# A change to a kernel

A Trainium2 kernel in raw Bass. Each change is traced through the code before it is run; then its result is given, and at the end why.

## The inputs

From the reference program:

~~~python
D_MODEL = 1024
BATCH = 1
SEQ = 512
DEPTH = 1
HEAD_DIM = 64
N_FOX_HEADS = 8
N_DIL_HEADS = 8
FOX_WIDTH = N_FOX_HEADS * HEAD_DIM
DIL_WIDTH = N_DIL_HEADS * HEAD_DIM
MIX_WIDTH = FOX_WIDTH + DIL_WIDTH
IN_WIDTH = 3 * FOX_WIDTH + N_FOX_HEADS + 3 * DIL_WIDTH
DILATION_PATTERNS = ((128, 1), (512, 4), (2048, 16))
Q_BLOCK = 128
RMS_EPS = 1e-6
NEG_INF = -1e30
PEER_HEADS = 8
PEER_NKEYS = 128
PEER_EXPERTS = PEER_NKEYS * PEER_NKEYS
PEER_TOPK = 16
PEER_QDIM = 256
PEER_HALF = PEER_QDIM // 2
PEER_CHUNK = 128
N_RET_HEADS = 8
RET_HEAD_DIM = D_MODEL // N_RET_HEADS
RET_WIDTH = N_RET_HEADS * RET_HEAD_DIM
RET_CHUNK = 128
ROPE_BASE = 10000.0
CONV_WIDTH = D_MODEL
CONV_GROUPS = 8
CONV_K = 3
FFN_HIDDEN = -(-8 * D_MODEL // (3 * 256)) * 256
EPS = 1e-6
N_MOD = 6
IN_SPLITS = [RET_WIDTH, RET_WIDTH, RET_WIDTH, RET_WIDTH,
             CONV_WIDTH, CONV_WIDTH, CONV_WIDTH,
             D_MODEL, D_MODEL]
IN_COLS = sum(IN_SPLITS)
_drawn_inputs = setup_inputs
def setup_inputs(seed=0):
    out = dict(first_inputs(seed))
    for name, value in second_inputs(seed + 1).items():
        if name != "x":
            out[name + "_2"] = value
    return out
def setup_inputs(seed=0):
    import zlib
    import numpy as np
    out = dict(_drawn_inputs(seed))
    spreads = {}
    factors = {'b_forget': 23.696,
     'ada_b_2': 3.128,
     'norm_mix_g_2': 8.0,
     'ret_w_out_2': 2.751,
     'norm_ffn_g_2': 64.0,
     'final_norm_g_2': 7.828}
    for name, (base, spread) in spreads.items():
        noise = np.random.default_rng([zlib.crc32(name.encode()), seed]).standard_normal(out[name].shape)
        drawn = base * np.exp(spread * noise) if base else spread * noise
        out[name] = __import__('jax').numpy.asarray(drawn.astype(out[name].dtype))
    for name, factor in factors.items():
        out[name] = (out[name] * factor).astype(out[name].dtype)
    return out
~~~

## The kernel

This version passes the check below. Parts that the changes do not touch are left out, as marked.

~~~python
from contextlib import ExitStack
import numpy as np
import concourse.bass as bass
from concourse import mybir
F32 = mybir.dt.float32
F32R = mybir.dt.float32r
BF16 = mybir.dt.bfloat16
I32 = mybir.dt.int32
U32 = mybir.dt.uint32
ALU = mybir.AluOpType
ACT = mybir.ActivationFunctionType
AX = mybir.AxisListType
T = 512
# ... lines 14 to 16 left out
NW = 4
W_BLOCK1 = 49
W_BLOCK2 = 162
EPS = 1e-6
class Queue:
    def __init__(self, sem):
        self.sem, self.n, self.ops, self.seen = sem, 0, [], {}
    def wait(self, *tokens):
        for t in tokens:
            if t is None:
                continue
            if isinstance(t, list):
                self.wait(*t)
                continue
            sem, value = t
            if self.seen.get(sem.num, 0) < value:
                self.seen[sem.num] = value
                self.ops.append(lambda e, s=sem, v=value: e.wait_ge(s, v))
    def quiet(self, fn, *tokens):
        self.wait(*tokens)
        self.ops.append(fn)
    def do(self, fn, *tokens):
        self.wait(*tokens)
        self.n += 1
        self.ops.append(lambda e: fn(e).then_inc(self.sem, 1))
        return (self.sem, self.n)
# ... lines 43 to 45 left out
class Lane:
    def __init__(self, sem):
        self.sem, self.n = sem, 0
class Slots:
    def __init__(self, bufs):
        self.bufs, self.free, self.i = list(bufs), [[] for _ in bufs], -1
    def take(self):
        assert any(f is not None for f in self.free)
        self.i = (self.i + 1) % len(self.bufs)
        while self.free[self.i] is None:
            self.i = (self.i + 1) % len(self.bufs)
        free, self.free[self.i] = self.free[self.i], None
        return self.i, self.bufs[self.i], free
def build_program(nc, x, wts, ut, vt, skt, small, cst, dmat, augd, pos, adaw, out):
    ctx = ExitStack()
    with ctx:
        def sem(name):
            return ctx.enter_context(nc.semaphore(name))
        base = -(-nc.sbuf_base // 64) * 64
        def at(name, kb, shape, dt):
            return nc.alloc_sbuf_tensor_at(name, shape, dt, offset=base + int(kb * 1024))
        PE, DVE, SC, GP = (Queue(sem(n)) for n in ("s_pe", "s_dve", "s_act", "s_pool"))
        SP = Queue(None)
        lanes = {}
        def dma(name, dst, src, *tokens):
            if name not in lanes:
                lanes[name] = Lane(sem("d_" + name))
            lane = lanes[name]
            if lane.n:
                SP.wait((lane.sem, 16 * lane.n))
            SP.wait(*tokens)
            lane.n += 1
            SP.ops.append(lambda e: e.dma_start(dst, src).then_inc(lane.sem, 16))
            return (lane.sem, 16 * lane.n)
        def copy(dst, src, *tokens, scale=None):
            if scale is None:
                return SC.do(lambda e: e.activation(dst, src, ACT.Copy), *tokens)
            return SC.do(lambda e: e.activation(dst, src, ACT.Copy, scale=scale), *tokens)
        def act(dst, src, func, *tokens, **kw):
            return SC.do(lambda e: e.activation(dst, src, func, **kw), *tokens)
        def tt(dst, a, b, op, *tokens):
            return DVE.do(lambda e: e.tensor_tensor(dst, a, b, op), *tokens)
        def ts(dst, a, s1, s2, op0, op1, *tokens):
            if op1 is None:
                return DVE.do(lambda e: e.tensor_scalar(dst, a, s1, None, op0), *tokens)
            return DVE.do(lambda e: e.tensor_scalar(dst, a, s1, s2, op0, op1), *tokens)
        def stt(dst, a, s, b, op0, op1, *tokens):
            return DVE.do(lambda e: e.scalar_tensor_tensor(out=dst, in0=a, scalar=s, in1=b,
                                                           op0=op0, op1=op1), *tokens)
        def mm(dst, lhs, rhs, start, stop, *tokens, last=False, skip=False):
            def fn(e):
                return e.matmul(dst, lhs, rhs, start=start, stop=stop, skip_group_check=skip)
            return PE.do(fn, *tokens) if last else PE.quiet(fn, *tokens)
        def vcopy(dst, src, *tokens):
            return DVE.do(lambda e: e.tensor_copy(dst, src), *tokens)
        def vset(dst, value, *tokens):
            return DVE.do(lambda e: e.memset(dst, value), *tokens)
        def recip(dst, src, *tokens):
            return DVE.do(lambda e: e.reciprocal(dst, src), *tokens)
        def reduce(dst, src, op, *tokens):
            return DVE.do(lambda e: e.tensor_reduce(dst, src, AX.X, op), *tokens)
        def turned(dst, src, *tokens):
            return PE.do(lambda e: e.transpose(dst, src, ident[:, :]), *tokens)
        def split(H, L, src, *tokens, scale=None):
            a = copy(H, src, *tokens, scale=scale)
            if scale is None:
                return [a, tt(L, src, H.bitcast(F32), ALU.subtract, a, *tokens)]
            return [a, stt(L, src, scale, H.bitcast(F32), ALU.mult, ALU.subtract, a, *tokens)]
# ... lines 114 to 116 left out
        ident = at("ident", 56, [128, 128], F32)
        iota = at("iota", 56.5, [128, 128], F32)
        ones = at("ones", 57, [128, 128], F32)
        identb = at("identb", 57.5, [128, 128], BF16)
        sm = at("sm", 57.75, [128, 144], F32)
        csil = at("csil", 58.3125, [128, 8], F32)
        mod = at("mod", 58.375, [128, 48], F32)
        gmod = at("gmod", 58.5625, [128, 16], F32)
        st = at("st", 58.625, [128, 64], F32)
        invf = at("invf", 58.875, [128, 1], F32)
        XH = at("XH", 60, [128, 8, T], F32R)
        XL = at("XL", 76, [128, 8, T], F32R)
        Tb = Slots([at(f"T{i}", 92 + 2 * i, [128, T], F32) for i in range(7)])
        F = 106
        P = [ctx.enter_context(nc.psum_tensor(f"P{i}", [128, T], F32)) for i in range(8)]
        pfree = [[] for _ in range(8)]
        def take(b):
            free, pfree[b] = pfree[b], None
            assert free is not None, b
            return P[b], free
        class Banks:
            def __init__(self, ids):
                self.ids, self.i = ids, -1
# ... lines 140 to 143 left out
        def everyone():
            now = [(q.sem, q.n) for q in (PE, DVE, SC, GP) if q.n]
            for q in (PE, DVE, SC, GP, SP):
                q.wait(*now)
# ... lines 148 to 151 left out
        state = {"dma": 0, "high": 0, "split": 0, "unit": 0}
# ... lines 153 to 160 left out
        def high_to(n):
            while state["high"] < min(n, len(stream)) and given_back(state["high"]):
                i = state["high"]
                load_to(i + 1)
                high_tok[i] = copy(WH[i % NW][:, :], RAW[i % NRAW][:, :], raw_tok[i], used_tok.get(i - NW))
                state["high"] += 1
        def split_to(n):
            while state["split"] < min(n, len(stream)) and given_back(state["split"]):
                i = state["split"]
                high_to(i + 1)
                s = i % NW
                split_tok[i] = [high_tok[i], tt(WL[s][:, :], RAW[i % NRAW][:, :], WH[s][:, :].bitcast(F32),
# ... lines 173 to 178 stand in the diff
            high_to(i + NW)
            split_to(i + NW - 1)
            assert i in split_tok
            PE.wait(split_tok[i])
            return i, WH[i % NW], WL[i % NW]
# ... lines 184 to 203 left out
        def tile(bank, unit, c, H, L, start, stop, last=False):
# ... lines 205 to 212 left out
        def feature_major(b, H, L, toks):
            bank, free = take(b)
            unit = next_unit()
            PE.wait(free)
            for k in range(8):
                PE.wait(toks[k])
                t = tile(bank, unit, k, H[:, k, :], L[:, k, :], k == 0, k == 7)
                tick()
            return t
        def feature_major_abreast(bs, H, L, toks):
            banks = [take(b) for b in bs]
            units = [next_unit() for _ in bs]
            done = [None] * len(bs)
            for k in range(8):
                PE.wait(toks[k])
                for n, (bank, free) in enumerate(banks):
                    PE.wait(free)
                    done[n] = tile(bank, units[n], k, H[:, k, :], L[:, k, :], k == 0, k == 7)
            return done
        CNT = at("CNT", F + 96, [128, T], F32)
# ... lines 233 to 243 stand in the diff
        d1 = vset(ones[:, :], 1.0)
        vcopy(ident[:, :], CS[:, 0:128], k_c)
        vcopy(identb[:, :], CS[:, 0:128])
        vcopy(iota[:, :], CS[:, 128:256])
        vcopy(CNT[:, :], CS[:, 256:768])
        vcopy(MDB[:, :], CS[:, 768:1280])
        vcopy(MCB[:, :], CS[:, 1280:1792])
        k_k = vcopy(invf[:, :], CS[:, 1792:1793])
        PE.wait(k_k)
        SC.wait(k_k)
        G1, G2, GF, GM, GN, GE = (sm[:, 8 * i:8 * i + 8] for i in range(6))
        ADB = sm[:, 48:96]
# ... lines 256 to 299 stand in the diff
            pend = None
            for k in range(8):
                i, t, f = Tb.take()
                v = last = stt(t[:, :], src[:, k, :], gain[:, k:k + 1], r[:, :], ALU.mult, ALU.mult, s, f, k_s, *more)
                if shift is not None:
                    v = ts(t[:, :], t[:, :], shift[:, k:k + 1], None, ALU.add, None, v)
# ... lines 306 to 308 left out
                def pend(k=k, i=i, t=t, a=a):
                    w = tt(XL[:, k, :], t[:, :], XH[:, k, :].bitcast(F32), ALU.subtract, a)
                    Tb.free[i] = [w]
                    outt.append([a, w])
            pend()
            pfree[b] = [last]
            return outt
        xin_t = [k_x[k // 2] for k in range(8)]
        high_to(NW)
# ... lines 318 to 324 stand in the diff
        cd = nc.dram_tensor("cdram", [2, 4, 8, T], F32, kind="Internal").ap()
        t, *first_qk = feature_major_abreast([1, 2, 3], XH, XL, xtok)
        v = ts(CA[0][:, :], P[1][0:8, :], BF, None, ALU.add, None, t, k_s)
        pfree[1] = [v]
        v2 = stt(CA[1][:, :], CA[0][:, :], -1.0, CA[0][:, :], ALU.mult, ALU.min, v)
        a = act(CA[1][:, :], CA[1][:, :], ACT.Exp, v2)
# ... lines 331 to 343 left out
        for br in range(2):
            for i in range(4):
                cd_tok.append(dma(f"cd{4 * br + i}", cd[br, i], CR[4 * br + i][:, :].bitcast(F32), w3 if br == 0 else w))
# ... lines 347 to 350 left out
        QK = [[at(f"QK{g}{i}", F + 48 + 16 * g + 4 * i, [128, 2, T], F32R) for i in range(4)] for g in range(2)]
        VV = [[at(f"VV{g}{i}", F + 80 + 4 * g + 2 * i, [128, 4, 128], F32R) for i in range(2)] for g in range(2)]
# ... lines 353 to 360 stand in the diff
        def heads_in(g):
            q = QK[g % 2]
# ... lines 363 to 390 left out
        def attend():
            steps = [(g, h, qb) for g in range(8) for h in range(2) for qb in range(4)]
            sb, tr = Banks([2, 3]), Banks([4, 5])
            S, E, N, R, PT = {}, {}, {}, {}, {}
            pt_read = []
            def scores(n):
                g, h, qb = steps[n]
                q = QK[g % 2]
                kw = 128 * (qb + 1)
                b, bank, free = sb.next()
                qs = slice(qb * 128, qb * 128 + 128)
                PE.wait(free, qk_tok[g], fill)
# ... lines 403 to 409 left out
            def soft(n):
                g, h, qb = steps[n]
                kw = 128 * (qb + 1)
# ... lines 413 to 421 left out
            def normal(n):
                g, h, qb = steps[n]
                kw = 128 * (qb + 1)
                i, pbuf, a = E[n]
                c = 4 * (n % 4)
                if g >= 4:
                    a = DVE.do(lambda e: e.tensor_tensor_reduce(
                        out=pbuf[:, 0:kw], in0=pbuf[:, 0:kw], in1=CNT[:, (3 - qb) * 128:T], scale=1.0,
                        scalar=0.0, op0=ALU.mult, op1=ALU.add, accum_out=st[:, c + 2:c + 3]), a)
                v = recip(st[:, c + 3:c + 4], st[:, c + 2:c + 3], a)
                v = ts(pbuf[:, 0:kw], pbuf[:, 0:kw], st[:, c + 3:c + 4], None, ALU.mult, None, v)
                N[n] = (i, pbuf, v)
            def turn(n):
# ... lines 435 to 440 left out
                src = bank[:, 0:128 * (qb + 1)].rearrange("p (k q) -> p k q", q=128)
                R[n] = (b, src, copy(PTH[:, 0:qb + 1, qb * 128:qb * 128 + 128], src, t, pt_read))
            def turn_low(n):
                g, h, qb = steps[n]
                b, src, a = R[n]
# ... lines 446 to 449 left out
            def values(n):
                nonlocal pt_read
                g, h, _ = steps[n]
                bank, free = take(6)
                PE.wait(free, PT[n - 3], PT[n - 2], PT[n - 1], PT[n], v_tok[g])
# ... lines 455 to 463 left out
                rows = slice(64 * h, 64 * h + 64)
                r = split(MH[rows, g, :], ML[rows, g, :], bank[rows, :], t, cd_tok)
                mtok[g] += r
                pfree[6] = r
            ns = len(steps)
            for n in range(ns + 5):
                while n < ns and ready["groups"] <= steps[n][0]:
# ... lines 471 to 487 stand in the diff
            heads_in(g)
        finish_side()
        hT = at("hT", F, [128, 8, T], F32)
        hx = [dma(f"x{j}", hT[:, 2 * j:2 * j + 2, :], xt[:, 2 * j:2 * j + 2, :], mtok) for j in range(4)]
        rms = Rms(4)
        for m in range(8):
# ... lines 494 to 502 stand in the diff
        CSV = at("CSV", F + 56, [128, 4, 8, 16], F32)
        CIX = at("CIX", F + 58, [128, 4, 8, 16], U32)
# ... lines 505 to 516 left out
        def key_scores(hp, qt):
            bank, free = take(6 + hp % 2)
            PE.wait(free, qt, sk)
            ks = slice(hp * 128, hp * 128 + 128)
            for tb in range(4):
                d = bank[:, tb * 128:tb * 128 + 128]
                q = slice(tb * 128, tb * 128 + 128)
                mm(d, QPH[hp % 2][:, q], SKH[:, ks], True, False)
                mm(d, QPH[hp % 2][:, q], SKL[:, ks], False, False)
                t = mm(d, QPL[hp % 2][:, q], SKH[:, ks], False, True, last=tb == 3)
            qfree[hp % 2] = [t]
            a = copy(S[:, hp, :, :], bank[:, :].rearrange("p (b k) -> p b k", b=4), t)
            pfree[6 + hp % 2] = [a]
            stok[hp] = a
# ... lines 531 to 537 left out
        def route():
# ... lines 539 to 544 left out
            for tb in range(4):
                for h in range(8):
                    i, c, f = Tb.take()
                    c = c[:, 0:256]
                    v1 = VAL[:, tb, 2 * h, :].unsqueeze(2).to_broadcast([128, 16, 16])
                    v2 = VAL[:, tb, 2 * h + 1, :].unsqueeze(1).to_broadcast([128, 16, 16])
                    t = tt(c.rearrange("p (a b) -> p a b", a=16), v1, v2, ALU.add,
                           toptok[2 * h, tb], toptok[2 * h + 1, tb], f)
                    t = top16(c, CSV[:, tb, h, :], CIX[:, tb, h, :], t)
                    Tb.free[i] = [t]
                    toptok["c", tb, h] = t
                    yield 6.0
        GR = at("GR", F + 68, [128, 4, 128], F32)
        U1 = at("U1", F + 70, [128, 128], U32)
# ... lines 559 to 570 stand in the diff
        dh = nc.dram_tensor("hdram", [32, 128, 4, T], F32, kind="Internal").ap()
        dg_tok, dh_tok = [], {}
        def gates():
            ittok = []
            for tb in range(4):
                c = CSV[:, tb, :, :]
# ... lines 577 to 585 left out
                for p in range(2):
# ... lines 587 to 591 left out
                    v1 = vcopy(AF[:, :], U1[:, :], v)
                    idv = IDX[:, tb, :, :].rearrange("p (h q) a -> p h q a", q=2)[:, :, p, :]
                    v2 = vcopy(IF[:, :, :], idv)
                    for hh in range(2):
# ... lines 596 to 602 left out
                        v = reduce(IS[:, p, 64 * hh:64 * hh + 64],
                                   D2[:, :].rearrange("p (s a) -> p s a", a=16), ALU.add, v)
                        yield 9.5
                    fin.append(v)
                bank, free = take(6)
                t = None
# ... lines 609 to 650 stand in the diff
                pfree[b] = [a]
                if n % 8 == 7:
# ... lines 653 to 676 stand in the diff
            for q in (PE, DVE, SC, GP):
                q.wait(wq_end)
            yield from gates()
        beside(background())
        hb = Banks([0, 1, 2, 3])
        GI = [at(f"GI{i}", F + 16 + 8 * i, [128, 16, 128], F32) for i in range(2)]
# ... lines 683 to 689 stand in the diff
        a_free = [[], [], []]
        a_ready = {}
        def fetch(g):
            s = g % 2
            gi_tok[g] = [
                dma(f"gi{s}", GI[s][:, :, :], dg[:, :, 4 * g:4 * g + 4, :].rearrange("g p i t -> p g (i t)"),
# ... lines 696 to 710 left out
        for i2 in range(128):
            if i2 == 124:
                finish_side()
                region = [(DVE.sem, DVE.n), (PE.sem, PE.n)]
                SC.wait(region)
                SP.wait(region)
                fetch(0)
            b, bank, free = hb.next()
            unit = next_unit()
            PE.wait(free)
            for k in range(8):
                PE.wait(xtok[k])
# ... lines 723 to 728 left out
            if i2 % 2 == 1:
                tk = dma(f"h{hi}", dh[i2 // 4, :, 2 * (i2 // 2 % 2):2 * (i2 // 2 % 2) + 2, :], hbuf[:, :, :], a)
                HID.free[hi] = [tk]
                dh_tok[i2 // 2] = tk
            if i2 == 126:
                activate(0)
                activate(1)
# ... lines 736 to 741 stand in the diff
                for c in range(6):
                    s = c % 2
                    w = dma(f"aw{s}", AW[s][:, :], adaw[k, :, 1024 * c:1024 * c + 1024], aw_free[s], u_end)
                    dst = ACC[:, 1024 * c:1024 * c + 1024]
                    if k == 0:
                        v = ts(dst, AW[s][:, :], csil[:, 0:1], None, ALU.mult, None, w, k_cs, u_end)
                    else:
                        v = stt(dst, AW[s][:, :], csil[:, k:k + 1], dst, ALU.mult, ALU.add, w, acc_tok[c])
# ... lines 750 to 755 stand in the diff
            unit = next_unit()
            s = i2 % 3
            PE.wait(a_ready[i2])
            ydone = []
            for d in range(8):
                if i2 == 0:
                    banks[d], free = take(d)
                    PE.wait(free)
                ydone.append(tile(banks[d], unit, d, AH[s][:, :], AL[s][:, :], i2 == 0, i2 == 127, last=i2 == 127))
                if i2 > 3:
                    tick()
            a_free[s] = [(PE.sem, PE.n)]
# ... lines 768 to 801 stand in the diff
        QR = [[at(f"QR{i}{j}", F + 64 + 8 * i + 2 * j, [128, T], F32R) for j in range(4)] for i in range(2)]
        offs = [0, 512, 896, 1152, 1280]
        SRH = at("SRH", F + 80, [128, 1280], F32R)
        SRL = at("SRL", F + 85, [128, 1280], F32R)
        COS = at("COS", F + 90, [128, T], F32)
        SIN = at("SIN", F + 92, [128, T], F32)
# ... lines 808 to 814 left out
        for dst, shift in ((SIN, 0.0), (COS, 0.25)):
# ... lines 816 to 829 left out
        Tb.free[ia] = [v]
        Tb.free[ib] = [v]
        qr_free, dm_free, vr_free = [[], []], [[], []], [[], []]
        rtok = [[] for _ in range(8)]
        heads = {}
        def rope(b, H, L, t, free):
            i, u, f = Tb.take()
            j, w, f2 = Tb.take()
            v1 = tt(u[:, :], P[b][:, :], COS[:, :], ALU.mult, t, f, k_cos)
            v2 = tt(w[0:64, :], P[b][64:128, :], SIN[64:128, :], ALU.mult, f2, k_sin)
# ... lines 840 to 846 left out
        def project(h):
            q = QR[h % 2]
            if h == 0:
                tq, tk, tv = feature_major_abreast([0, 1, 7], XH, XL, xtok)
# ... lines 851 to 853 left out
            else:
                tq = feature_major(0, XH, XL, xtok)
                rq = rope(0, q[0], q[1], tq, qr_free[h % 2])
                tk = feature_major(1, XH, XL, xtok)
                rk = rope(1, q[2], q[3], tk, qr_free[h % 2])
                tv = feature_major(0, XH, XL, xtok)
                bv = 0
            i, u, f = Tb.take()
            a = copy(u[:, :], P[bv][:, :], tv, f)
            pfree[bv] = [a]
            t = feature_major(1, XH, XL, xtok)
            bank, free = take(7)
# ... lines 866 to 874 stand in the diff
            kd = dma(f"dm{h % 2}", DM[h % 2][:, :], dmat[:, T * h:T * h + T], dm_free[h % 2])
            heads[h] = (rq + rk, rv, i, sg, a, kd)
        def retain():
# ... lines 878 to 888 stand in the diff
                    rtok[h] = r
                return end
            for h in range(8):
                while h not in heads:
                    yield None
                qk, rv, gi, sg, ga, kd = heads[h]
# ... lines 895 to 922 left out
                PE.wait(free, rv)
                vh, vl = VR[h % 2]
                for kb in range(4):
                    d = bank[:, 128 * kb:T]
                    s = slice(offs[kb], offs[kb + 1])
                    mm(d, vh[:, kb, :], SRH[:, s], kb == 0, False, pts[kb])
                    mm(d, vh[:, kb, :], SRL[:, s], False, False)
# ... lines 930 to 955 stand in the diff
        CH = at("CH", F + 64, [128, 8, T], F32R)
        CL = at("CL", F + 80, [128, 8, T], F32R)
        U = [at(f"UC{i}", F + 96 + 2.0625 * i, [128, 516], F32) for i in range(2)]
        MG = at("MG", F + 16, [128, 8, T], F32)
        mgt = [None] * 8
# ... lines 961 to 972 stand in the diff
                over = [(PE.sem, PE.n), (DVE.sem, DVE.n), (SC.sem, SC.n)]
                DVE.wait(over)
                SC.wait(over)
                uz = [vset(U[i][:, 0:2], 0.0) for i in range(2)]
            u = U[m % 2]
            v = tt(u[:, 2:514], P[bu][:, :], c[:, :], ALU.mult, tu, a, uf[m % 2], uz)
            pfree[bu] = [v]
            v = ts(c[:, :], u[:, 0:512], CW[:, m:m + 1], None, ALU.mult, None, v)
# ... lines 981 to 988 stand in the diff
        def gate(b):
            t = feature_major(b, XH, XL, xtok)
            i, sg, f = Tb.take()
            a = act(sg[:, :], P[b][:, :], ACT.Sigmoid, t, f)
            pfree[b] = [a]
            return i, sg, a
        def merge(m):
            b = 4 * (m % 2)
            ia, sa, aa = gate(b)
            if m == 7:
                ib, sb_, ab = gate(b + 2)
                x_read = [(PE.sem, PE.n)]
# ... lines 1001 to 1003 left out
            v1 = tt(MG[:, m, :], P[b + 1][:, :], sa[:, :], ALU.mult, t, aa)
            pfree[b + 1] = [v1]
            Tb.free[ia] = [v1]
            if m < 7:
                ib, sb_, ab = gate(b + 2)
# ... lines 1009 to 1021 left out
        rms = Rms(4)
        hb = Banks([0, 1, 2, 3])
        for m in range(8):
            b = m % 4
            if m == 0:
                ts3 = feature_major_abreast([0, 1, 2], XH, XL, gtok)
# ... lines 1028 to 1036 stand in the diff
        FHb = at("FHb", F + 60, [128, 11, T], F32R)
        FLb = [at(f"FLb{i}", F + 82 + 2 * i, [128, 1, T], F32R) for i in range(9)]
        ftok = []
# ... lines 1040 to 1046 left out
        for _ in range(2):
# ... lines 1048 to 1054 left out
        sub.free = [Tb.free[i] for i in rest]
        tail = [tl[0][:, :], tl[1][:, :]]
        for m in range(NF):
# ... lines 1058 to 1067 left out
            H, L = fpart(m)
# ... lines 1069 to 1074 left out
        rms = Rms(4)
        for m in range(8):
            bank, free = take(m % 4)
            PE.wait(free)
            for k in range(NF):
                if n % 8 == 0:
                    unit = next_unit()
                H, L = fpart(k)
                PE.wait(ftok[k])
                t = tile(bank, unit, n % 8, H, L, k == 0, k == NF - 1, last=k == NF - 1)
# ... lines 1085 to 1091 stand in the diff
        for k in range(8):
            v = stt(hT[:, k, :], hT[:, k, :], GE[:, k:k + 1], r[:, :], ALU.mult, ALU.mult, s_)
            last.append(dma(f"o{k % 4}", ot[:, k, :], hT[:, k, :], v))
        SP.wait(last)
        block = ctx.enter_context(nc.Block())
        @block.sync
        def _(e):
            SP.play(e)
        @block.tensor
        def _(e):
            PE.play(e)
        @block.vector
        def _(e):
            DVE.play(e)
        @block.scalar
        def _(e):
            SC.play(e)
        @block.gpsimd
        def _(e):
# ... lines 1111 to 1146 left out
    col = lambda m, h: m[:, 128 * h:128 * h + 128]
# ... lines 1148 to 1153 left out
    q, k, v, gr, b, c, u, ga, gb = (w2[:, 1024 * i:1024 * i + 1024] for i in range(9))
# ... lines 1155 to 1172 left out
    small = np.zeros((128, 144), np.float32)
# ... lines 1174 to 1179 left out
    cst, dmat, augd = constants()
# ... lines 1181 to 1192 left out
~~~

## The check

Each version is built for the chip and then run in the instruction-level simulator with its race detector on. The run must end, and the outputs must be finite and agree with the reference within bounds. A version can fail by a data race, a semaphore race, a deadlock, NaN or inf, wrong values, a read of memory that it has not written, or a refusal by the build. The simulator fills memory that was never written with NaN and refuses most reads of bytes that still belong to an earlier tile.

## Change 1, to the kernel above

~~~diff
--- before.py
+++ after.py
@@ -173,6 +173,9 @@
                                                 ALU.subtract, high_tok[i], used_tok.get(i - NW))]
                 load_to(i + NRAW)
                 state["split"] += 1
+        def split_ahead():
+            high_to(state["unit"] + NW)
+            split_to(state["unit"] + NW)
         def next_unit():
             i = state["unit"]
             state["unit"] += 1
@@ -233,11 +236,11 @@
         MDB = at("MDB", F + 98, [128, T], BF16)
         MCB = at("MCB", F + 99, [128, T], BF16)
         CS = at("CS", F + 48, [128, 1793], F32)
-        k_c = dma("c0", CS[:, :], cst)
-        k_s = dma("c1", sm[:, :], small)
         XIN = at("XIN", F, [128, 8, T], F32)
         xt = x.rearrange("(k p) t -> p k t", p=128)
         k_x = [dma(f"x{j}", XIN[:, 2 * j:2 * j + 2, :], xt[:, 2 * j:2 * j + 2, :]) for j in range(4)]
+        k_s = dma("c1", sm[:, :], small)
+        k_c = dma("c0", CS[:, :], cst)
         AD = at("AD", F + 16, [8, 4, T], F32)
         k_ad = dma("c2", AD[:, :, :], augd)
         load_to(NRAW)
@@ -256,44 +259,75 @@
         CW = sm[:, 96:120]
         CV = sm[:, 120:128]
         BF = sm[0:8, 128:129]
-        def root(dst, b, scale, p, *free):
+        def diagonal(b, col, p):
             i, q, f = Tb.take()
             v = []
             for c in range(4):
                 s = slice(128 * c, 128 * c + 128)
                 v.append(DVE.do(lambda e, c=c, s=s: e.tensor_tensor_reduce(
                     out=q[:, s], in0=P[b][:, s], in1=ident[:, :], scale=1.0, scalar=0.0,
-                    op0=ALU.mult, op1=ALU.add, accum_out=st[:, 48 + c:49 + c]), p, f))
+                    op0=ALU.mult, op1=ALU.add, accum_out=st[:, col + c:col + c + 1]), p, f))
             pfree[b] = [v[-1]]
+            return i, q, v
+        def diagonals(q, col, tok):
+            return [ts(q[:, 128 * c:128 * c + 128], ident[:, :], st[:, col + c:col + c + 1], None,
+                       ALU.mult, None, tok) for c in range(4)]
+        def spread(dst, part, *free):
+            i, q, v = part
+            t = mm(P[dst][:, :], ones[:, :], q[:, :], True, True, v, *free, last=True)
+            Tb.free[i] = [t]
+            return t
+        def inverse_root(b, scale, p):
+            i, q, v = diagonal(b, 48, p)
             v = ts(st[:, 52:56], st[:, 48:52], scale, EPS, ALU.mult, ALU.add, v)
             v = recip(st[:, 56:60], st[:, 52:56], v)
             a = act(st[:, 60:64], st[:, 56:60], ACT.Sqrt, v)
-            v = []
-            for c in range(4):
-                v.append(ts(q[:, 128 * c:128 * c + 128], ident[:, :], st[:, 60 + c:61 + c], None, ALU.mult, None, a))
-            t = mm(P[dst][:, :], ones[:, :], q[:, :], True, True, v, *free, last=True)
-            Tb.free[i] = [t]
-            return t
+            return i, q, diagonals(q, 60, a)
         class Rms:
-            def __init__(self, b):
-                self.b, self.k, self.wait = b, 0, None
+            def __init__(self, b, groups=(7, 1), gain=None):
+                self.b, self.groups, self.gain = b, groups, gain
+                self.k, self.n, self.g = 0, 0, 0
+                self.acc, self.new, self.ready = None, None, None
                 self.bank, self.free = take(b)
-            def flush(self):
-                if self.wait:
-                    k, i, sq, a = self.wait
-                    self.p = mm(self.bank[:, :], ones[:, :], sq[:, :], k == 0, k == 7, a, self.free, d1, last=True)
+            def product(self):
+                if self.ready:
+                    i, sq, a = self.ready
+                    self.p = mm(self.bank[:, :], ones[:, :], sq[:, :], self.g == 0,
+                                self.g == len(self.groups) - 1, a, self.free, d1, last=True)
                     Tb.free[i] = [self.p]
-                    self.wait = None
-            def add(self, src, tok):
+                    self.g += 1
+                    self.ready = None
+            def settle(self):
+                if self.new:
+                    i, sq, a = self.new
+                    self.new = None
+                    if self.acc is None:
+                        self.acc = (i, sq, a)
+                    else:
+                        j, acc, b = self.acc
+                        v = tt(acc[:, :], acc[:, :], sq[:, :], ALU.add, a, b)
+                        Tb.free[i] = [v]
+                        self.acc = (j, acc, v)
+                    self.n += 1
+                    if self.n == self.groups[self.k]:
+                        self.ready, self.acc, self.n = self.acc, None, 0
+                        self.k += 1
+            def add(self, k, src, tok):
                 i, sq, sf = Tb.take()
-                a = act(sq[:, :], src, ACT.Square, tok, sf)
-                self.flush()
-                self.wait = (self.k, i, sq, a)
-                self.k += 1
+                kw = {} if self.gain is None else {"scale": self.gain[:, k:k + 1]}
+                a = act(sq[:, :], src, ACT.Square, tok, sf, **kw)
+                self.product()
+                self.settle()
+                self.new = (i, sq, a)
+            def total(self):
+                self.product()
+                self.settle()
+                self.product()
+                return self.p
             def end(self, b):
-                self.flush()
+                part = inverse_root(self.b, 1.0 / 1024, self.total())
                 bank, free = take(b)
-                return bank, root(b, self.b, 1.0 / 1024, self.p, free)
+                return bank, spread(b, part, free)
         def norm_split(src, factor, gain, shift, b, *more):
             r, s = factor
             outt = []
@@ -318,7 +352,7 @@
         split_to(NW - 1)
         rms = Rms(0)
         for k in range(8):
-            rms.add(XIN[:, k, :], xin_t[k])
+            rms.add(k, XIN[:, k, :], xin_t[k])
         xtok = norm_split(XIN, rms.end(1), G1, None, 1)
         CA = [at(f"CA{i}", F + 24 + 2 * i, [8, T], F32) for i in range(4)]
         CR = [at(f"CR{i}", F + 32 + 2 * i, [8, T], F32R) for i in range(8)]
@@ -353,8 +387,9 @@
         fill = []
         for g in range(2):
             for i in range(4):
-                fill.append(vset(QK[g][i][64:128, :, :].bitcast(F32), 0.0, k_k))
-        ones_tok = [vset(QK[g][i][64:68, :, :].bitcast(F32), 1.0, fill) for g in range(2) for i in (0, 2)]
+                fill.append(GP.do(lambda e, q=QK[g][i]: e.memset(q[64:128, :, :].bitcast(F32), 0.0), k_k))
+        ones_tok = [GP.do(lambda e, q=QK[g][i]: e.memset(q[64:68, :, :].bitcast(F32), 1.0), fill)
+                    for g in range(2) for i in (0, 2)]
         mtok = [[] for _ in range(8)]
         qk_tok, v_tok, qk_read, v_read = {}, {}, {}, {}
         ready = {"groups": 0}
@@ -471,17 +506,18 @@
                     yield None
                 if 0 <= n - 4 < ns:
                     turn_low(n - 4)
-                    if steps[n - 4][2] == 3:
-                        values(n - 4)
                 if n < ns:
                     scores(n)
                 if 0 <= n - 1 < ns:
                     soft(n - 1)
                 if 0 <= n - 2 < ns:
                     normal(n - 2)
+                yield 1.5
+                if 0 <= n - 4 < ns and steps[n - 4][2] == 3:
+                    values(n - 4)
                 if 0 <= n - 3 < ns:
                     turn(n - 3)
-                yield 2.9
+                yield 1.4
         heads_in(0)
         beside(attend())
         for g in range(1, 8):
@@ -494,9 +530,11 @@
             t = feature_major(m % 4, MH, ML, mtok)
             v = tt(hT[:, m, :], P[m % 4][:, :], hT[:, m, :], ALU.add, t, hx[m // 2])
             pfree[m % 4] = [v]
-            rms.add(hT[:, m, :], v)
-        xtok = norm_split(hT, rms.end(5), G2, None, 5)
+            rms.add(m, hT[:, m, :], v)
+        split_ahead()
+        factor = rms.end(5)
         everyone()
+        xtok = norm_split(hT, factor, G2, None, 5)
         S = at("S", F + 16, [128, 16, 4, 128], F32)
         VAL = at("VAL", F + 48, [128, 4, 16, 16], F32)
         IDX = at("IDX", F + 52, [128, 4, 16, 16], U32)
@@ -559,12 +597,12 @@
         AF = at("AF", F + 70.5, [128, 128], F32)
         IF = at("IF", F + 71, [128, 8, 16], F32)
         IS = at("IS", F + 71.5, [128, 2, 128], F32)
-        I1T = at("I1T", F + 72.5, [128, T], F32)
-        I2T = at("I2T", F + 74.5, [128, T], F32)
-        GTH = at("GTH", F + 76.5, [128, T], F32R)
-        GTL = at("GTL", F + 78.5, [128, T], F32R)
-        OA = [at(f"OA{i}", F + 80.5 + 4 * i, [128, 2, 4, 128], F32R) for i in range(2)]
-        OB = [at(f"OB{i}", F + 88.5 + 2 * i, [128, 4, 128], F32R) for i in range(2)]
+        IT = at("IT", F + 72.5, [128, 2, T], BF16)
+        GT = at("GT", F + 74.5, [128, 3, T], BF16)
+        IOT = at("IOT", F + 77.5, [128, 128, 4], BF16)
+        GRT = at("GRT", F + 78.5, [128, 2, 128], F32)
+        OE = [at(f"OE{i}", F + 79.5 + 2 * i, [128, 2, 128, 4], BF16) for i in range(3)]
+        OM = [at(f"OM{i}", F + 85.5 + 3 * i, [128, 3, 128, 4], BF16) for i in range(2)]
         HID = Slots([at(f"HID{i}", F + 92.5 + 4 * i, [128, 2, T], F32) for i in range(2)])
         GS = [at(f"GS{i}", F + 16 + 16 * i, [128, 128, 32], F32) for i in range(2)]
         dg = nc.dram_tensor("gdram", [16, 128, 128, 32], F32, kind="Internal").ap()
@@ -609,42 +647,42 @@
                 for n, s in enumerate((IS[:, 0, :], IS[:, 1, :], GR[:, tb, :])):
                     t = turned(bank[:, n * 128:n * 128 + 128], s, fin, vg, free)
                 q = slice(tb * 128, tb * 128 + 128)
-                a1 = copy(I1T[:, q], bank[:, 0:128], t)
-                a2 = copy(I2T[:, q], bank[:, 128:256], t)
-                a3 = copy(GTH[:, q], bank[:, 256:384], t)
-                v = tt(GTL[:, q], bank[:, 256:384], GTH[:, q].bitcast(F32), ALU.subtract, a3)
-                pfree[6] = [a3, v]
+                a2 = copy(IT[:, :, q], bank[:, 0:256].rearrange("p (a b) -> p a b", a=2), t)
+                v = vcopy(GT[:, 0, q], bank[:, 256:384], a2)
+                v = tt(GRT[:, 0, :], bank[:, 256:384], GT[:, 0, q], ALU.subtract, v)
+                pfree[6] = [a2, v]
+                v = vcopy(GT[:, 1, q], GRT[:, 0, :], v)
+                v = tt(GRT[:, 1, :], GRT[:, 0, :], GT[:, 1, q], ALU.subtract, v)
+                v = vcopy(GT[:, 2, q], GRT[:, 1, :], v)
                 DVE.wait(t)
-                ittok.append([a1, a2, a3, v])
+                ittok.append([a2, v])
                 yield 1.0
-            oa_free, ob_free = [[], []], [[], []]
+            oe_free, om_free = [[], [], []], [[], []]
             gs_free = [[], []]
             sdone = toptok["c", 3, 7]
-            built = {}
+            for j in range(4):
+                v = vcopy(IOT[:, :, j], iota[:, :])
+            same, scaled = {-1: v}, {}
             def hot(n):
-                s, tb = n % 2, n // 32
-                for j in range(4):
-                    t = 4 * n + j
-                    for half, g in enumerate((GTH, GTL)):
-                        va = ts(OA[s][:, half, j, :], iota[:, :], I1T[:, t:t + 1], g[:, t:t + 1].bitcast(F32),
-                                ALU.is_equal, ALU.mult, ittok[tb], oa_free[s])
-                    if j == 3:
-                        va = ts(OB[s][:, j, :], iota[:, :], I2T[:, t:t + 1], None, ALU.is_equal, None, ob_free[s])
-                    else:
-                        vb = GP.do(lambda e, t=t, j=j, s=s: e.tensor_scalar(
-                            OB[s][:, j, :], iota[:, :], I2T[:, t:t + 1], None, ALU.is_equal),
-                            ittok[tb], ob_free[s])
-                built[n] = [va, vb]
+                q = slice(4 * n, 4 * n + 4)
+                same[n] = tt(OE[n % 3][:, :, :, :], IOT[:, :, :].unsqueeze(1).to_broadcast([128, 2, 128, 4]),
+                             IT[:, :, q].unsqueeze(2).to_broadcast([128, 2, 128, 4]), ALU.is_equal,
+                             same[-1], ittok[n // 32], oe_free[n % 3])
+            def weigh(n):
+                q = slice(4 * n, 4 * n + 4)
+                scaled[n] = tt(OM[n % 2][:, :, :, :],
+                               OE[n % 3][:, 0, :, :].unsqueeze(1).to_broadcast([128, 3, 128, 4]),
+                               GT[:, :, q].unsqueeze(2).to_broadcast([128, 3, 128, 4]), ALU.mult,
+                               same[n], om_free[n % 2])
             def grid(n):
-                s = n % 2
                 b = 6 + n % 2
                 bank, free = take(b)
-                PE.wait(built[n], free)
+                PE.wait(scaled[n], free)
                 for j in range(4):
                     d = bank[:, j * 128:j * 128 + 128]
-                    mm(d, OA[s][:, 0, j, :], OB[s][:, j, :], True, False)
-                    tk = mm(d, OA[s][:, 1, j, :], OB[s][:, j, :], False, True, last=j == 3)
-                oa_free[s], ob_free[s] = [tk], [tk]
+                    for k in range(3):
+                        tk = mm(d, OM[n % 2][:, k, :, j], OE[n % 3][:, 1, :, j], k == 0, k == 2, last=j == 3 and k == 2)
+                oe_free[n % 3], om_free[n % 2] = [tk], [tk]
                 g, o = n // 8, 4 * (n % 8)
                 dst = GS[g % 2][:, :, o:o + 4].rearrange("p i t -> p t i")
                 a = copy(dst, bank[:, :].rearrange("p (t i) -> p t i", t=4), tk, gs_free[g % 2], sdone)
@@ -653,24 +691,33 @@
                     tk = dma(f"g{g % 2}", dg[g], GS[g % 2][:, :, :], a)
                     gs_free[g % 2] = [tk]
                     dg_tok.append(tk)
-            for n in range(129):
+            for n in range(130):
                 if n < 128:
                     hot(n)
-                if n:
-                    grid(n - 1)
+                if 0 <= n - 1 < 128:
+                    weigh(n - 1)
+                if n > 1:
+                    grid(n - 2)
                 yield 4.1
         def queries(hp, b, t):
             qt = split(QPH[hp % 2][:, :], QPL[hp % 2][:, :], P[b][:, :], t, qfree[hp % 2])
             pfree[b] = qt
-            key_scores(hp, qt)
+            return hp, qt
         bg = route()
-        for hp, t in enumerate(feature_major_abreast([0, 1, 2], XH, XL, xtok)):
-            queries(hp, hp, t)
+        ts3 = feature_major_abreast([0, 1, 2], XH, XL, xtok)
+        behind = queries(0, 0, ts3[0])
+        for hp in range(1, 3):
+            now = queries(hp, hp, ts3[hp])
+            key_scores(*behind)
+            behind = now
         beside(bg)
         for hp in range(3, 16):
             b = hp % 4
             t = feature_major(b, XH, XL, xtok)
-            queries(hp, b, t)
+            now = queries(hp, b, t)
+            key_scores(*behind)
+            behind = now
+        key_scores(*behind)
         wq_end = [(PE.sem, PE.n), (DVE.sem, DVE.n), (SC.sem, SC.n)]
         def background():
             yield from bg
@@ -683,7 +730,10 @@
         HI = [at(f"HI{i}", F + 32 + 8 * i, [128, 4, T], F32) for i in range(2)]
         AH = [at(f"AH{i}", F + 48 + 2 * i, [128, T], F32R) for i in range(3)]
         AL = [at(f"AL{i}", F + 54 + 2 * i, [128, T], F32R) for i in range(3)]
-        ACC = at("ACC", 60, [128, 6144], F32)
+        ACC = at("ACC", F + 60, [128, 6144], F32)
+        ACL = at("ACL", F + 60, [128, 6144], F32R)
+        ACH = at("ACH", 60, [128, 6144], F32R)
+        ONE = at("ONE", F + 84, [128, 2], F32R)
         AW = [at(f"AW{i}", 84 + 4 * i, [128, 1024], F32) for i in range(2)]
         gi_free = [[], []]
         gi_tok = {}
@@ -736,6 +786,7 @@
         u_end = (PE.sem, PE.n)
         acc_tok = {}
         k_cs = act(csil[:, :], CV, ACT.Silu, k_s)
+        ach_tok = []
         def modulation():
             aw_free = [[], []]
             for k in range(8):
@@ -750,6 +801,11 @@
                     aw_free[s] = [v]
                     acc_tok[c] = v
                     yield 16
+            for c in range(12):
+                q = slice(512 * c, 512 * c + 512)
+                a = copy(ACH[:, q], ACC[:, q], acc_tok[c // 2], u_end)
+                ach_tok.append([a, tt(ACL[:, q], ACC[:, q], ACH[:, q].bitcast(F32), ALU.subtract, a)])
+                yield 8
         beside(modulation())
         banks = {}
         for i2 in range(128):
@@ -768,34 +824,54 @@
             if i2 + 2 < 128:
                 activate(i2 + 2)
         finish_side()
+        one = vset(ONE[:, :].bitcast(F32), 1.0)
+        split_ahead()
         for d in range(8):
             v = tt(hT[:, d, :], P[d][:, :], hT[:, d, :], ALU.add, ydone[d])
             pfree[d] = [v]
             if d == 0:
-                rms = Rms(0)
-            rms.add(hT[:, d, :], v)
-        r, s_ = rms.end(1)
-        bank, free = take(2)
-        PE.wait(free)
-        for n in range(48):
-            t = mm(bank[:, n:n + 1], ACC[:, n * 128:n * 128 + 128], ones[:, 0:1], True, True,
-                   acc_tok[n // 8], last=n == 47)
-        rms = Rms(3)
-        for k in range(8):
-            v = stt(hT[:, k, :], hT[:, k, :], GF[:, k:k + 1], r[:, :], ALU.mult, ALU.mult, s_)
-            rms.add(hT[:, k, :], v)
-        pfree[1] = [v]
-        v = tt(mod[:, :], bank[:, 0:48], ADB, ALU.add, t)
-        pfree[2] = [v]
+                mbank, free = take(0)
+                PE.wait(free, one, ach_tok)
+                for n in range(48):
+                    w = slice(n * 128, n * 128 + 128)
+                    mm(mbank[:, 2 * n:2 * n + 2], ACH[:, w], ONE[:, :], True, False)
+                    tm = mm(mbank[:, 2 * n:2 * n + 2], ACL[:, w], ONE[:, :], False, True, last=n == 47)
+            if d == 1:
+                rms1 = Rms(1, (2, 2, 2, 1, 1))
+            if d == 2:
+                rms2 = Rms(2, (2, 2, 2, 1, 1), GF)
+                for k in range(2):
+                    rms1.add(k, hT[:, k, :], v)
+                    rms2.add(k, hT[:, k, :], v)
+            if d > 1:
+                rms1.add(d, hT[:, d, :], v)
+                rms2.add(d, hT[:, d, :], v)
+        everyone()
+        v = tt(mod[:, :], mbank[:, 0:96].rearrange("p (n c) -> p n c", c=2)[:, :, 0], ADB, ALU.add, tm)
+        pfree[0] = [v]
+        p1, p2 = rms1.total(), rms2.total()
+        i1_, q1, v1 = diagonal(1, 32, p1)
+        i2_, q2, v2 = diagonal(2, 48, p2)
+        va = ts(st[:, 36:40], st[:, 32:36], 1.0 / 1024, EPS, ALU.mult, ALU.add, v1)
+        va = recip(st[:, 40:44], st[:, 36:40], va)
+        vb = tt(st[:, 52:56], st[:, 48:52], st[:, 40:44], ALU.mult, va, v2)
+        vb = ts(st[:, 52:56], st[:, 52:56], 1.0 / 1024, EPS, ALU.mult, ALU.add, vb)
+        vb = recip(st[:, 56:60], st[:, 52:56], vb)
+        vb = tt(st[:, 56:60], st[:, 56:60], st[:, 40:44], ALU.mult, vb)
+        ab = act(st[:, 60:64], st[:, 56:60], ACT.Sqrt, vb)
+        aa = act(st[:, 44:48], st[:, 40:44], ACT.Sqrt, va)
         v = ts(gmod[:, 0:8], mod[:, 8:16], 1.0, None, ALU.add, None, v)
         v = tt(gmod[:, 0:8], gmod[:, 0:8], GM, ALU.mult, v)
-        v = ts(gmod[:, 8:16], mod[:, 32:40], 1.0, None, ALU.add, None, v)
-        k_mod = tt(gmod[:, 8:16], gmod[:, 8:16], GN, ALU.mult, v)
+        v = tt(gmod[:, 0:8], gmod[:, 0:8], GF, ALU.mult, v)
+        vn = ts(gmod[:, 8:16], mod[:, 32:40], 1.0, None, ALU.add, None, v)
+        k_mod = tt(gmod[:, 8:16], gmod[:, 8:16], GN, ALU.mult, vn)
         SH_M, GT_M, SH_F, GT_F = mod[:, 0:8], mod[:, 16:24], mod[:, 24:32], mod[:, 40:48]
-        DVE.wait(t)
-        SC.wait(t)
-        xtok = norm_split(hT, rms.end(4), gmod[:, 0:8], SH_M, 4, k_mod)
-        everyone()
+        bank, free = take(4)
+        factor = bank, spread(4, (i2_, q2, diagonals(q2, 60, ab)), free)
+        _, free = take(3)
+        t_r1 = spread(3, (i1_, q1, diagonals(q1, 44, aa)), free)
+        xtok = norm_split(hT, factor, gmod[:, 0:8], SH_M, 4, k_mod)
+        h_read = xtok[-1]
         VR = [[at(f"VR{i}{j}", F + 16 + 4 * i + 2 * j, [128, 4, 128], F32R) for j in range(2)] for i in range(2)]
         RH = at("RH", F + 32, [128, 8, T], F32R)
         RL = at("RL", F + 48, [128, 8, T], F32R)
@@ -866,9 +942,16 @@
             for c in range(4):
                 tv = turned(bank[:, 128 * c:128 * c + 128], u[:, 128 * c:128 * c + 128], a, free)
             Tb.free[i] = [tv]
-            rv = split(VR[h % 2][0][:, :, :], VR[h % 2][1][:, :, :],
-                       bank[:, :].rearrange("p (b c) -> p b c", b=4), tv, vr_free[h % 2])
-            pfree[7] = rv
+            b4 = bank[:, :].rearrange("p (b c) -> p b c", b=4)
+            c = 8 * (h % 2)
+            v = reduce(st[:, c:c + 4], b4, ALU.add, tv)
+            v = ts(st[:, c + 4:c + 8], st[:, c:c + 4], -1.0 / 128, None, ALU.mult, None, v)
+            i, u, f = Tb.take()
+            u4 = u[:, :].rearrange("p (b c) -> p b c", b=4)
+            v = tt(u4, b4, st[:, c + 4:c + 8].unsqueeze(2).to_broadcast([128, 4, 128]), ALU.add, v, f)
+            pfree[7] = [v]
+            rv = split(VR[h % 2][0][:, :, :], VR[h % 2][1][:, :, :], u4, v, vr_free[h % 2])
+            Tb.free[i] = rv
             i, sg, f = Tb.take()
             a = act(sg[:, :], P[1][:, :], ACT.Silu, t, f)
             pfree[1] = [a]
@@ -878,11 +961,11 @@
             sr_free = []
             sb = Banks([2, 3])
             ending = None
-            def normal(h, i, y, j, q, gi, sg, ga, t):
+            def normal(h, i, y, part):
                 def end():
-                    v = tt(y[:, :], y[:, :], sg[:, :], ALU.mult, ga)
-                    Tb.free[gi] = [v]
-                    v = tt(y[:, :], y[:, :], P[6][:, :], ALU.mult, v, t)
+                    _, free = take(6)
+                    t = spread(6, part, free)
+                    v = tt(y[:, :], y[:, :], P[6][:, :], ALU.mult, t)
                     pfree[6] = [v]
                     r = split(RH[:, h, :], RL[:, h, :], y[:, :], v)
                     Tb.free[i] = r
@@ -930,26 +1013,22 @@
                     t = mm(d, vl[:, kb, :], SRH[:, s], False, kb == 3, last=kb == 3)
                 sr_free = [t]
                 vr_free[h % 2] = [t]
-                i, y, f = Tb.take()
-                a = copy(y[:, :], bank[:, :], t, f)
-                pfree[4] = [a]
-                yield 3.6
-                bank, free = take(5)
-                t = mm(bank[:, :], ones[:, :], y[:, :], True, True, a, free, last=True)
-                v = stt(y[:, :], bank[:, :], -1.0 / 128, y[:, :], ALU.mult, ALU.add, t)
-                pfree[5] = [v]
                 j, sq, f = Tb.take()
-                a = act(sq[:, :], y[:, :], ACT.Square, v, f)
+                a = act(sq[:, :], bank[:, :], ACT.Square, t, f)
+                v = tt(sg[:, :], bank[:, :], sg[:, :], ALU.mult, ga, a)
+                pfree[4] = [a, v]
                 yield 3.6
                 bank, free = take(5)
                 t = mm(bank[:, :], ones[:, :], sq[:, :], True, True, a, free, last=True)
                 Tb.free[j] = [t]
-                _, free = take(6)
-                t = root(6, 5, 1.0 / 128, t, free)
-                ending = normal(h, i, y, j, sq, gi, sg, ga, t)
+                ending = normal(h, gi, sg, inverse_root(5, 1.0 / 128, t))
                 yield 3.6
             ending()
         project(0)
+        for k in range(8):
+            v = stt(hT[:, k, :], hT[:, k, :], GF[:, k:k + 1], P[3][:, :], ALU.mult, ALU.mult, t_r1, h_read)
+        pfree[3] = [v]
+        h_tok = v
         beside(retain())
         for h in range(1, 8):
             project(h)
@@ -961,12 +1040,12 @@
         ctok = []
         uf = [[], []]
         for m in range(8):
-            tb_ = feature_major(0, XH, XL, xtok)
-            tc = feature_major(1, XH, XL, xtok)
+            bb, bc, bu = ((0, 1, 7), (2, 3, 4), (0, 1, 5))[0 if m == 0 else 2 - m % 2]
+            tb_ = feature_major(bb, XH, XL, xtok)
+            tc = feature_major(bc, XH, XL, xtok)
             i, c, f = Tb.take()
-            a = copy(c[:, :], P[1][:, :], tc, f)
-            pfree[1] = [a]
-            bu = 7 if m == 0 else 2 + m % 2
+            a = copy(c[:, :], P[bc][:, :], tc, f)
+            pfree[bc] = [a]
             tu = feature_major(bu, XH, XL, xtok)
             if m == 0:
                 finish_side()
@@ -981,8 +1060,8 @@
             v = stt(c[:, :], u[:, 1:513], CW[:, 8 + m:9 + m], c[:, :], ALU.mult, ALU.add, v)
             v = stt(c[:, :], u[:, 2:514], CW[:, 16 + m:17 + m], c[:, :], ALU.mult, ALU.add, v)
             uf[m % 2] = [v]
-            v = tt(c[:, :], P[0][:, :], c[:, :], ALU.mult, v, tb_)
-            pfree[0] = [v]
+            v = tt(c[:, :], P[bb][:, :], c[:, :], ALU.mult, v, tb_)
+            pfree[bb] = [v]
             r = split(CH[:, m, :], CL[:, m, :], c[:, :], v)
             Tb.free[i] = r
             ctok.append(r)
@@ -1028,9 +1107,11 @@
             t = ts3[m] if m < 3 else feature_major(b, XH, XL, gtok)
             v = stt(hT[:, m, :], P[b][:, :], GT_M[:, m:m + 1], hT[:, m, :], ALU.mult, ALU.add, t)
             pfree[b] = [v]
-            rms.add(hT[:, m, :], v)
-        xtok = norm_split(hT, rms.end(5), gmod[:, 8:16], SH_F, 5)
+            rms.add(m, hT[:, m, :], v)
+        split_ahead()
+        factor = rms.end(5)
         everyone()
+        xtok = norm_split(hT, factor, gmod[:, 8:16], SH_F, 5)
         FH = at("FH", F + 16, [128, 11, T], F32R)
         FL = at("FL", F + 38, [128, 11, T], F32R)
         NF = 22
@@ -1085,7 +1166,7 @@
                 n += 1
             v = stt(hT[:, m, :], bank[:, :], GT_F[:, m:m + 1], hT[:, m, :], ALU.mult, ALU.add, t)
             pfree[m % 4] = [v]
-            rms.add(hT[:, m, :], v)
+            rms.add(m, hT[:, m, :], v)
         r, s_ = rms.end(5)
         ot = out.rearrange("(k p) t -> p k t", p=128)
         last = []
~~~

### Trace

1. Hunks in order.
- `split_ahead`: weight ring, WH/WL slots.
- Input DMAs reordered: x0..3, c1, c0.
- `root` becomes `diagonal`, `diagonals`, `spread`, `inverse_root`; `Rms` sums squares on DVE; Tb slots, st columns.
- QK fills move to GpSimd.
- `attend`: `values` moves behind a yield; bank 6.
- `everyone()` moves ahead of `norm_split` (three places).
- Gates: bf16 IT, GT, IOT, OE (3 slots), OM (2), fp32 GRT; banks 6, 7.
- `key_scores` lags by one.
- ACC moves to F+60; ACL aliases it; ACH at 60; ONE.
- Layer boundary: mbank (bank 0), rms1, rms2, banks 1 to 4, st 32:64.
- `project`: V centred, st 0:16.
- `retain`: sg reused as y; banks 4, 5, 6.
- hT scaling deferred, reads P[3]; `h_tok`.
- Conv banks rotate.

2. `Rms`, groups (7,1). add(1) makes sq0 the accumulator; add(2)..add(7) fold sq1..sq6 with tokens a, b, and n reaches 7, so ready is set. `total()` issues product g=0 (start), settles sq7 (n=1), issues product g=1 (stop). At most three Tb slots are held. Groups (2,2,2,1,1) sum to 8: products at add 3, 5, 7 and two in `total`, g=4 stops. Two such objects hold at most six of seven slots. `diagonal` writes all four blocks of q, and `diagonals` waits on the Sqrt, which chains back to those writes.

3. Boundary arithmetic. placeholder The factor sqrt(a/(that+eps)) equals r1·r2, and gmod gains GF. The values agree. Both `rms.add(k, ..., v)` at d=2 carry the d=2 DVE token, a count that covers d=0 and 1. Banks 3 and 4 are released at d=3, 4. The `gmod[:, 0:8]` writer count lies below `k_mod`, which `norm_split` waits on.

4. ACC and ACL. F+60..F+84 lies above AL (ends F+60) and below ONE and HID (F+92.5). It overlays GT, IOT, OE, OM; the first write carries `u_end`, a PE count after `finish_side()` at i2=124, and the grid matmuls waited on the DVE writers of those bytes. The copy to ACH waits on `acc_tok[c // 2]` and `u_end` (XH, XL readers). The in-place `tt` waits on `a`, and `a` implies k=7. ACH spans 60..84, AW starts at 84. mbank groups are sequential: start then stop on columns 2n:2n+2, so cleared bits harm no open group. `everyone()` precedes the `norm_split` write over ACH.

5. Does the moved `everyone()` leave `norm_split` unordered against new names? First place: S at F+16 and above do not touch hT (F..F+16), XH, XL or Tb. `pfree[5]` guards bank 5. Third and fourth places likewise for VR and FH, which start at F+16.

6. QK fills on GpSimd. The memsets target SBUF, partitions 64:128 and 64:68, legal there. They wait on `k_k`, the last DVE read of CS at F+48. The ones wait on `fill`. `scores` waits on `fill`. The consumer of `ones_tok` is left out. CR7 ends at F+48.

7. `values` after the yield. For n=7: `turn_low(3)`, yield, `values(3)`, `turn(4)`. `pt_read` is set before `turn(4)` copies into PTH, and `turn_low(4)` follows at n=8. The order that matters holds.

8. Gates, DVE neighbours. GRT[:,0] for tb=1 waits on `a2` and on its own vcopy token, a later DVE count than tb=0's readers. Bank 6: `a2` on ACT, then DVE after `a2`; `pfree[6]` holds both. IOT's four copies write disjoint columns; `same[-1]` is the last count. OE slot: hot(3) writes OE[0] in trip 3; grid(0) ran in trip 2 and set `oe_free[0]`; that token implies `scaled[0]`, the DVE reader. weigh(2) writes OM[0] in trip 3, also behind grid(0). Trip 129 runs grid(127) only. Extents: OE ends F+85.5, OM F+91.5. Indices below 128 are exact in bf16; three bf16 parts carry the gate. Product is [i1, i2] as before.

9. `key_scores` lag. queries(2) writes QPH[0] with `qfree[0]`, set by key_scores(0) in the previous trip. In the second loop queries(3) follows key_scores(1). `route` consumes `stok` inside ticks; those lines are left out.

10. `project` centring. The `reduce` writes st[c:c+4] with token `tv` only. The earlier reader for h−2 is the `ts`, followed by a `tt` that waits on it, so DVE has waited past it. The `ts` write of st[c+4:c+8] waits on the reduce, a later count than the old `tt`. Centring V over its free dimension equals centring the output, since the output is linear in V. `normal` now multiplies sg in earlier; bank 4 is read by ACT, then DVE after `a`.

11. Deferred hT scaling and P[3]. `take(3)` leaves `pfree[3]` None through `project(0)`, which uses banks 0, 1, 7. The `stt` loop waits on `t_r1` and `h_read`, whose DVE count covers all `norm_split` reads. ACT's Square reads ended before `everyone()`. `pfree[3] = [v]` is set before `retain` takes bank 3. `h_tok` is defined and appears in no printed line. The later reader, `stt(hT[:, m, :], P[b], GT_M, hT...)` with token t, runs on DVE after many waits on later DVE counts (`uf`, the v chains), so it is ordered.

12. Tb pressure in `retain` with `project`. sg is now held until `ending()`, one head later, plus q of `inverse_root`. If all of them could meet, sg(h−1), q(h−1), sg(h), sg(h+1), and two in `rope` would be held: six. The old code held y, sg and more over the same span, and freed q at once; the new count is equal. The interleave depends on left-out `tick` lines.

13. Conv banks. m=0 uses (0,1,7), index `2 - m % 2` gives (2,3,4) for odd m and (0,1,5) for even m. `finish_side()` at m=0 has ended `retain`: banks 2, 3, 4 released, 5 released in `diagonal`, 6 in `end`. Each bank is released within its trip.

14. ONE. `one = vset(ONE[:, :].bitcast(F32), 1.0)` has no token. ONE is at F+84, 8 bytes. Earlier occupant: OE[2], F+83.5..F+85.5, written by DVE, read by DVE in `weigh` and by PE in grid. DVE waited on `u_end` in `modulation`, which covers those reads. ONE is a float32r matmul operand written through an F32 view, as are the QK fills. Whether a moving operand of two float32r columns is accepted, the Trainium skill does not say. ACL is written as F32R by `tt` over bytes it reads under the name ACC: same elements, full overlap, `tensor_tensor` has no two-port mode. PE reads under ACL after `ach_tok`.

15. First `Rms` with gain: `scale=GF[:, k:k+1]` reads sm on ACT; ACT waited on DVE tokens that followed `k_s`. The first `Rms` product waits `d1`; DVE queue blocks on `k_c` first, which only delays.

16. Weighing. No fault follows from the printed lines. The riskiest new access is the aliasing of ACC and ACL at F+60 over the gate buffers, closed by `u_end` on the first write and `ach_tok` on the PE read; next come the GpSimd fills, closed by `k_k` and `fill`, with the `ones_tok` consumer unseen. The forecast is a pass.

Verdict before the run: it passes the check (chance of passing: 62 in 100).

### Result

The version passed the check.

## Why change 1 passed

A near version failed with a data race:

~~~text
PsumBankConflict: PSUM bank conflict (core 0): Activation READ(P6) and the earlier DVE READ(P6) both use PSUM bank 6, partitions 0-31, and nothing orders them: the earlier instruction is DVE instruction #1177 and engine Activation is only synchronized with DVE instructions through #1175.
Prior Instruction I-20170 : DVE TensorCopy wait:S[s_pe]>=377 out=[dt.bfloat16@GT_137_set:[[1536, 128], [1, 128]]] in=[dt.float32@P6_set+256:[[512, 128], [1, 128]]]  update:S[s_dve]++1
[cut]
~~~

From that version to this one:

~~~diff
--- before.py
+++ after.py
@@ -649,5 +649,5 @@
                 q = slice(tb * 128, tb * 128 + 128)
                 a2 = copy(IT[:, :, q], bank[:, 0:256].rearrange("p (a b) -> p a b", a=2), t)
-                v = vcopy(GT[:, 0, q], bank[:, 256:384], t)
+                v = vcopy(GT[:, 0, q], bank[:, 256:384], a2)
                 v = tt(GRT[:, 0, :], bank[:, 256:384], GT[:, 0, q], ALU.subtract, v)
                 pfree[6] = [a2, v]
@@ -1016,5 +1016,5 @@
                 j, sq, f = Tb.take()
                 a = act(sq[:, :], bank[:, :], ACT.Square, t, f)
-                v = tt(sg[:, :], bank[:, :], sg[:, :], ALU.mult, ga, t)
+                v = tt(sg[:, :], bank[:, :], sg[:, :], ALU.mult, ga, a)
                 pfree[4] = [a, v]
                 yield 3.6
~~~

The easiest place to break is PSUM bank 6 in `gates`. The passing kernel read this bank on ScalarE three times, and VectorE entered only behind `a3`. The change replaces those lines with one ScalarE read, `a2 = copy(IT[:, :, q], bank[:, 0:256]...)`, and VectorE reads of `bank[:, 256:384]`. The columns are disjoint and both sides only read. The Trainium skill, "PSUM — Partial Sum Buffer", states that two different engines on one bank and quadrant collide even so, reads against reads included.

The line that holds is `v = vcopy(GT[:, 0, q], bank[:, 256:384], a2)`: VectorE waits for the ScalarE copy to complete, the following `tt` waits on `v`, and `pfree[6] = [a2, v]` holds back the next TensorE write.

The near version passes `t` there, so both engines start from the same TensorE token. The message names I-20170, a DVE TensorCopy from P6 at offset 256 into GT that waits only on `s_pe`, against an Activation read of P6, likely the `a2` copy. Message and skill page agree.

The new read in `retain`, `tt(sg[:, :], bank[:, :], sg[:, :], ALU.mult, ga, a)`, follows the same rule behind the Square. Its failure with `t` is not run separately. The pass settles nothing about the chip.

The trace in hindsight. Step 8 decided it: VectorE reads bank 6 after `a2`. Step 10 closed bank 4 likewise. Step 16 ranked the ACC aliasing riskiest, while the near version failed on bank 6.

Step 5 is false where it says "Third and fourth places": the hunks hold three, as step 1 counts, with the layer boundary second. Step 4 is false in listing OM under ACC: ACC ends at F+84 and OM starts at F+85.5. Step 10 is false in placing the sg multiply in `normal`: the diff takes it out of `normal` and puts it in the body of `retain`. Step 15 is false in that the DVE queue blocks on `k_c` first: `d1 = vset(ones[:, :], 1.0)` is queued ahead of that wait. Step 14 says DVE's `u_end` wait covers grid's reads; that holds. Steps 6, 9 and 12 rested on left-out lines (`ones_tok` consumer, `route`, `tick`); "the new count is equal" was a guess. The pass shows that the left-out lines and the two-column float32r operand hold, for the build and simulator only; it does not show that the slot counts are equal.

To carry over. When a change splits the evacuation of one PSUM bank and quadrant between ScalarE and VectorE, check that the second engine's read waits on the first engine's token rather than on the shared TensorE token, even for reads of disjoint columns.
